# A change to a kernel

A Trainium2 kernel in raw Bass. Each change is traced through the code before it is run; then its result is given, and at the end why.

## The inputs

From the reference program:

~~~python
D_MODEL = 1024
BATCH = 1
SEQ = 2048
DEPTH = 1
CHUNK = 64
EPS = 1e-6
GLA_HEADS = 4
GLA_DK = D_MODEL // 2 // GLA_HEADS
GLA_DV = D_MODEL // GLA_HEADS
GLA_RANK = 16
GLA_TAU = 16.0
SWA_HD = 64
SWA_HEADS = D_MODEL // SWA_HD
SWA_KV_HEADS = max(SWA_HEADS // 8, 1)
WINDOW = 128
WINDOW_CHUNKS = max(WINDOW // CHUNK, 1)
ROPE_THETA = 10000.0
GLA_QK = GLA_HEADS * GLA_DK
GLA_V = GLA_HEADS * GLA_DV
SWA_Q = SWA_HEADS * SWA_HD
SWA_KV = SWA_KV_HEADS * SWA_HD
SPLITS = (GLA_QK, GLA_QK, GLA_V, GLA_RANK, GLA_V, SWA_Q, SWA_KV, SWA_KV, SWA_Q, D_MODEL, D_MODEL)
D_IN = GLA_QK + GLA_QK + GLA_V + GLA_RANK + GLA_V + SWA_Q + SWA_KV + SWA_KV + SWA_Q + D_MODEL + D_MODEL
kernel_name = "hybrid_gla_swa_sink_gated_merge"
_drawn_inputs = setup_inputs
def setup_inputs(seed: int = 0) -> dict:
    key = jax.random.key(seed)
    ks = jax.random.split(key, 16)
    f32 = jnp.float32
    x = jax.random.normal(ks[0], (BATCH, SEQ, D_MODEL), f32)
    offset = jax.random.randint(ks[1], (BATCH, 1), 0, 4096, dtype=jnp.int32)
    positions = (offset + jnp.arange(SEQ, dtype=jnp.int32)[None, :]).astype(jnp.int32)
    g_pre = 1.0 + 0.02 * jax.random.normal(ks[2], (DEPTH, D_MODEL), f32)
    w_in = jax.random.normal(ks[3], (DEPTH, D_MODEL, D_IN), f32) * D_MODEL ** -0.5
    w_decay_up = jax.random.normal(ks[4], (DEPTH, GLA_RANK, GLA_QK), f32) * GLA_RANK ** -0.5
    b_decay_up = 0.1 * jax.random.normal(ks[5], (DEPTH, GLA_QK), f32)
    g_gla = 1.0 + 0.02 * jax.random.normal(ks[6], (DEPTH, GLA_HEADS, GLA_DV), f32)
    attn_sinks = 0.5 * jax.random.normal(ks[7], (DEPTH, SWA_HEADS), f32)
    w_branch_gla = jax.random.normal(ks[8], (DEPTH, GLA_V, D_MODEL), f32) * GLA_V ** -0.5
    w_branch_swa = jax.random.normal(ks[9], (DEPTH, SWA_Q, D_MODEL), f32) * SWA_Q ** -0.5
    b_merge = 0.02 * jax.random.normal(ks[10], (DEPTH, 2 * D_MODEL), f32)
    w_out = jax.random.normal(ks[11], (DEPTH, D_MODEL, D_MODEL), f32) * D_MODEL ** -0.5
    g_post = 1.0 + 0.02 * jax.random.normal(ks[12], (DEPTH, D_MODEL), f32)
    return {"x": x, "positions": positions, "g_pre": g_pre, "w_in": w_in,
            "w_decay_up": w_decay_up, "b_decay_up": b_decay_up, "g_gla": g_gla,
            "attn_sinks": attn_sinks, "w_branch_gla": w_branch_gla, "w_branch_swa": w_branch_swa,
            "b_merge": b_merge, "w_out": w_out, "g_post": g_post}
def setup_inputs(seed=0):
    import zlib
    import numpy as np
    out = dict(_drawn_inputs(seed))
    spreads = {}
    factors = {'g_gla': 3.944, 'attn_sinks': 8.0, 'b_merge': 8.0, 'g_post': 4.081}
    for name, (base, spread) in spreads.items():
        noise = np.random.default_rng([zlib.crc32(name.encode()), seed]).standard_normal(out[name].shape)
        drawn = base * np.exp(spread * noise) if base else spread * noise
        out[name] = __import__('jax').numpy.asarray(drawn.astype(out[name].dtype))
    for name, factor in factors.items():
        out[name] = (out[name] * factor).astype(out[name].dtype)
    return out
~~~

## The kernel

This version passes the check below. Parts that the changes do not touch are left out, as marked.

~~~python
import numpy as np
import concourse.bass as bass
from concourse import mybir
from contextlib import ExitStack
from collections import namedtuple
P = 128
D = 1024
SEQ = 2048
SB = 1024
NSB = SEQ // SB
HT = SB // 2
NT = SB // P
KH = 4
HEADS_A, DK, DV = 4, 128, 256
CH = 64
HD = 64
RANK = 16
TAU = 16.0
EPS = 1e-6
# ... lines 20 to 22 left out
ORDER = ([("v", 0), ("qk", 0), ("v", 1)]
# ... lines 24 to 28 left out
NGS = len(ORDER)
NH = 29
PLAIN = 3
Group = namedtuple("Group", "n sb kind idx fast at size")
GROUPS = []
# ... lines 34 to 39 left out
NS = GROUPS[-1].at + GROUPS[-1].size
SLOT = [(g, i) for g in GROUPS for i in range(g.size)]
BASE = [GROUPS[sb * NGS].at for sb in range(NSB)]
# ... lines 43 to 61 left out
QUARTER = {"B11": 0, "B12": 1, "B21": 2, "B22": 3}
# ... lines 63 to 66 left out
    for _j, _name in enumerate(FAST_ORDER if _g.fast else PLAIN_ORDER if _g.n else FIRST_ORDER):
# ... lines 68 to 78 left out
for _sb in range(NSB):
    _h = H_SLOT[_sb]
    GA_SLOT.append(dict(A11=_h["A11"], A12=_h["S2"], A21=_h["S1"], A22=_h["S3"]))
    GB_SLOT.append(dict(A11=_h["A12"], A12=_h["A22"], A21=_h["S4"], A22=_h["A11"]))
    Y_SLOT.append(dict(A11=_h["S2"], A12=_h["S1"], A21=_h["S3"], A22=7))
    H_SLOT.append(dict(A11=_h["A22"], S2=_h["S4"], S1=_h["A11"], S3=_h["S2"], A12=_h["S1"], A22=_h["S3"],
                       S4=_h["A12"]))
QUARTERS = ("A11", "A12", "A21", "A22")
Fill = namedtuple("Fill", "n sb what name place load split free")
FILLS = []
def fill(sb, what, name, place, load, split, free):
    FILLS.append(Fill(len(FILLS), sb, what, name, place, load, split, free))
for _name in ("A11", "A12", "A21", "A22", "S1", "S2", "S4", "S3"):
    fill(0, "h", _name, H_SLOT[0][_name], -1, dict(S1=8, S2=12, S4=15, S3=8 * PLAIN - 1).get(_name, -1),
# ... lines 93 to 100 stand in the diff
        fill(_sb, "gb", _name, GB_SLOT[_sb][_name], _e + _load, _e + _split, _e + _free)
    if _sb + 1 < NSB:
        for _name, _load, _split, _free in (("A11", 60, 64, 59), ("S2", 61, 66, 62), ("S1", 68, 70, 63),
                                            ("S4", 70, 74, 58), ("S3", 76, 92, 90), ("A12", 78, 95, 91),
                                            ("A22", 96, 98, 94)):
            fill(_sb + 1, "h", _name, H_SLOT[_sb + 1][_name], _e + _load, _e + _split, _e + _free)
FILL_NO = {(f.sb, f.what, f.name): f.n for f in FILLS}
NHEAD = 8
# ... lines 109 to 111 left out
BLOB = 18
LR = (28, 29)
DECAY = {31 + 15 * t // 4: t for t in range(NT)}
KV = [GROUPS[sb * NGS + ORDER.index(("kvB", 0))].at for sb in range(NSB)]
# ... lines 116 to 122 stand in the diff
RB_JOB = 6
HPREP = {104 + 20 * j: j for j in range(KH)}
# ... lines 125 to 135 stand in the diff
        unit = 2.0 ** (np.floor(np.log2(abs(rest))) - 6)
        part = float(np.round(rest / unit) * unit)
        parts.append(part)
        rest -= part
    return parts + [float(np.float32(rest))]
COLS = dict(gpre=8, ggla=8, bmerge=16, gpost=8, inv_freq=1, half_pi=1, one=1, ind=2, ones=2, sinks=16)
# ... lines 142 to 157 left out
def build(nc, x, xq, w, wd, wlr, pos, cols, mats, out):
# ... lines 159 to 180 left out
    with ExitStack() as ctx:
# ... lines 182 to 199 left out
        tmp = [tile(f"tmp{n}", [P, HT], f32, tmp_at[n]) for n in range(2)]
# ... lines 201 to 239 left out
        ga = tile("ga", [P, 4, P], f32, m + 19 * K1)
# ... lines 241 to 246 left out
        acc = [tile(f"acc{n}", [P, HT], f32, m + 16 * K1 + 2 * K1 * n) for n in range(2)]
        tab = tile("tab", [P, 2, SB], f32, stage_at)
        v_tm = tile("v_tm", [P, 4, P], f32, stage_at + 16 * K1)
        rb = tile("rb", [P, 2, HT], f32, stage_at)
        x_tok = [tile(f"x_tok{n}", [P, D], f32, stage_at + 4 * K1 + 4 * K1 * n) for n in range(2)]
        hx = [tile(f"hx{n}", [P, HT], f32, stage_at + 4 * K1 + 2 * K1 * n) for n in range(7)]
# ... lines 253 to 256 left out
        keep = [tile(f"keep{n}", [P, 8, HT], f32, a_at[end[q]]) for n, q in enumerate(("A11", "A22"))]
        x_end = [tile("x_end0", [P, 8, HT], f32, a_at[end["S4"]]), tile("x_end1", [P, 8, HT], f32, stage_at)]
# ... lines 259 to 265 left out
        r_sm = tile("r_sm", [P, 10, NT], f32)
# ... lines 267 to 272 left out
        cs, c0 = {}, 0
# ... lines 274 to 277 left out
        pu = [ctx.enter_context(nc.psum_tensor(f"pu{b}", [P, HT], f32)) for b in range(3)]
        pm = [ctx.enter_context(nc.psum_tensor(f"pm{b}", [P, HT], f32)) for b in range(5)]
        def sem(name):
            return ctx.enter_context(nc.semaphore(name))
        const_in, pos_in, prep_in, tab_in, blob_in = (sem(n) for n in ("const_in", "pos_in", "prep_in", "tab_in",
                                                                       "blob_in"))
        xs_in = [sem(f"xs_in{q}") for q in range(4)]
        x_head_in = [sem(f"x_head_in{t}") for t in range(NT)]
        first_in = [sem(f"first_in{n}") for n in range(2)]
        raw_in = [sem(f"raw_in{n}") for n in range(2)]
        fill_ok = [sem(f"fill_in_ok{n}") for n in range(2)]
        ct_out = [sem(f"ct_out{n}") for n in range(4)]
        blob_out, tab_out, pad_out, vtm_out, gb_out, ga_out, h_out = (
            sem(n) for n in ("blob_out", "tab_out", "pad_out", "vtm_out", "gb_out", "ga_out", "h_out"))
        dw_out = [sem(f"dw_out{n}") for n in range(2)]
        swa_in = [sem(f"swa_in{n}") for n in range(2)]
        swa_v_in = [sem(f"swa_v_in{n}") for n in range(2)]
        swa_z_in = sem("swa_z_in")
        gla_in = [sem(f"gla_in{n}") for n in range(2)]
        gla_z_in = sem("gla_z_in")
        gate_in = [sem(f"gate_in{n}") for n in range(2)]
        ya_in = [sem(f"ya_in{n}") for n in range(2)]
        xt_in = [sem(f"xt_in{n}") for n in range(2)]
        hx_in = sem("hx_in")
        norm_in = [sem(f"norm_in{n}") for n in range(NORM_BUFS)]
        norm_out = [sem(f"norm_out{n}") for n in range(NORM_BUFS)]
        x_end_in = [sem(f"x_end_in{n}") for n in range(2)]
        end_out = sem("end_out")
        prod_ok, lr_ok, lg_ok, sf_ok, vtr_ok, sc_ok, pt_ok, pv_ok, tr_ok, up_ok, rd_ok, ot_ok, sum_ok, rb_ok = (
            sem(n) for n in ("prod_ok", "lr_ok", "lg_ok", "sf_ok", "vtr_ok", "sc_ok", "pt_ok", "pv_ok", "tr_ok",
                             "up_ok", "rd_ok", "ot_ok", "sum_ok", "rb_ok"))
# ... lines 309 to 315 stand in the diff
        c_ok = [sem(f"c_ok{n}") for n in range(4)]
        f_ok = [sem(f"f_ok{n}") for n in range(4)]
        plain_ok = sem("plain_ok")
        u2_ok, u4_ok, t3_ok, t1_ok, t2_ok, t4_ok, a_lo_d_ok, dve_seq, prep_d_ok, trig_ok, rstd_ok = (
            sem(n) for n in ("u2_ok", "u4_ok", "t3_ok", "t1_ok", "t2_ok", "t4_ok", "a_lo_d_ok", "dve_seq",
                             "prep_d_ok", "trig_ok", "rstd_ok"))
        h_ok, s_ok, lrk_lo_ok, log_ok, la_lo_ok, ntop_ok, p_ok, pt_d_ok, gb_ok = (
            sem(n) for n in ("h_ok", "s_ok", "lrk_lo_ok", "log_ok", "la_lo_ok", "ntop_ok", "p_ok", "pt_d_ok", "gb_ok"))
        kd_ok, st_ok, o_r_ok, ga_ok, ya_ok, yb_ok, y_ok, hx_ok, n_stt_ok = (
            sem(n) for n in ("kd_ok", "st_ok", "o_r_ok", "ga_ok", "ya_ok", "yb_ok", "y_ok", "hx_ok", "n_stt_ok"))
        w_lo_ok, a_lo_p_ok, y_lo_ok, acc_ok, n_add_ok, zero_ok, ones_ok, e_add_ok = (
            sem(n) for n in ("w_lo_ok", "a_lo_p_ok", "y_lo_ok", "acc_ok", "n_add_ok", "zero_ok", "ones_ok",
                             "e_add_ok"))
        def as_f32(ap):
            return ap.bitcast(f32)
        def flat(ap):
            return ap.rearrange("p a b -> p (a b)")
# ... lines 333 to 381 left out
        HEAD_PART = dict(A11=(xs[:, 0, :, :], h_ok, 4), A12=(xs[:, 1, :, :], h_ok, 8),
                         A21=(xs[:, 2, :, :], h_ok, 12), A22=(xs[:, 3, :, :], h_ok, 16),
# ... lines 384 to 387 left out
        def _(sp):
# ... lines 389 to 392 left out
            def load_fill(f):
# ... lines 394 to 402 left out
                if f.what == "ga":
# ... lines 404 to 411 left out
                    src = ga_d
                else:
                    sp.wait_ge(gb_out, 16 * 16 * (f.sb + 1))
                    src = gb_d
# ... lines 416 to 555 left out
            for s in range(NS + 10):
# ... lines 557 to 582 left out
                if r == BLOB:
                    if sb == 0:
# ... lines 585 to 587 left out
                        sp.wait_ge(a_lo_p_ok, FILL_NO[0, "h", "S2"] + 1)
                    else:
                        sp.wait_ge(prod_ok, BASE[1])
# ... lines 591 to 597 left out
                if s == KV[sb]:
                    if sb == 0:
                        sp.wait_ge(tab_out, 32)
                    f = FILL_NO[sb, "h", "S3" if sb == 0 else "A22"]
                    sp.wait_ge(a_lo_d_ok, f + 1)
                    sp.wait_ge(a_lo_p_ok, f + 1)
                    for k in range(2):
                        for c in range(4):
                            go(tab[c * 32:(c + 1) * 32, k, :], tab_d[k, :, sb * SB:(sb + 1) * SB], tab_in)
                if s - KV[sb] in (9, 11):
                    half = 1 if s - KV[sb] == 9 else 0
                    n = 2 * sb + 1 - half
# ... lines 610 to 617 stand in the diff
                if r - 8 in SWA:
                    job = SWA[r - 8]
                    n = 16 * sb + job
                    g, t = divmod(job, NT)
# ... lines 622 to 641 left out
                if sb == 0:
# ... lines 643 to 649 left out
                        go(x_tok[t % 2][:, :], x[SB + t * P:SB + (t + 1) * P, :], xt_in[t % 2])
                    if r + 4 in HPREP:
                        j = HPREP[r + 4]
                        sp.wait_ge(x_sq_ok, NT)
# ... lines 654 to 661 stand in the diff
                            go(h_d[name][:, j, :], hx[k][:, :], h_out)
                else:
                    if r + 4 in NORM:
                        c = NORM[r + 4]
# ... lines 666 to 670 left out
                        e_, half = c // 2, c % 2
                        go(n_raw[b][:, :], raw_d[e_ * P:(e_ + 1) * P, half * HT:(half + 1) * HT], norm_in[b])
                        go(n_x[b][:, :], xq[0, 2 * half + e_ % 2, :, e_ // 2, :], norm_in[b])
                    if r - 2 in NORM:
                        c = NORM[r - 2]
                        b = c % NORM_BUFS
                        e_, half = c // 2, c % 2
                        sp.wait_ge(n_add_ok, c + 1)
                        go(out[e_ * P:(e_ + 1) * P, half * HT:(half + 1) * HT], n_raw[b][:, :], norm_out[b])
                    if e == 65:
                        sp.wait_ge(prod_ok, YBASE[1] + 64)
                        for half in range(2):
# ... lines 683 to 693 stand in the diff
            for c in ct_out:
                sp.wait_ge(c, 16 * len(STORED))
            sp.wait_ge(pad_out, 32)
            sp.wait_ge(end_out, 16 * 16)
        @block.tensor
        def _(pe):
            tr = nc.tensor.transpose
            def mm(dst, weights, moving, start=True, stop=True, again=False):
                if again:
                    return nc.tensor.matmul(dst, weights, moving, start=start, stop=stop, skip_group_check=True)
                return nc.tensor.matmul(dst, weights, moving, start=start, stop=stop)
            def fill_ready(sb, what, name):
                n = FILL_NO[sb, what, name]
                pe.wait_ge(a_lo_d_ok, n + 1)
                pe.wait_ge(a_lo_p_ok, n + 1)
# ... lines 709 to 744 left out
            def product(s):
# ... lines 746 to 766 left out
                bank = pu[bank_of(g, i)]
# ... lines 768 to 770 left out
                for j in range(KH):
                    if g.kind == "out" and g.idx == 0:
                        pe.wait_ge(y_lo_ok, 16 * g.sb + 4 * j + QUARTERS.index(name) + 1)
                    for k, (wgt, tok) in enumerate(((w_hi, a_hi), (w_hi, a_lo), (w_lo, a_hi))):
                        ins = mm(bank[:, :], wgt[n][:, j, :], tok[place][:, j, :],
                                 start=begin and j == 0 and k == 0, stop=finish and j == KH - 1 and k == 2,
                                 again=g.fast)
                ins.then_inc(prod_ok, 1)
            def first_product(g, i, name, col, begin, finish):
                f = FILL_NO[0, "h", name]
                n, place = OPERAND_NO[0, col], H_SLOT[0][name]
                bank = pu[bank_of(g, i)]
# ... lines 783 to 822 left out
            def decay_sums(n):
                pe.wait_ge(la_lo_ok, n + 1)
                pe.wait_ge(dw_ok, n)
                pe.wait_ge(vtm_ok, 2 * (n // NT + 1))
                b = n % 2
                for k, part in enumerate((la_hi, la_lo)):
                    mm(pm[4][:, :], blob[:, LATER0:NBLOB], part[b][:, :], start=k == 0, stop=k == 1)
                for h in range(HEADS_A):
                    ins = mm(pm[b][:, 2 * h:2 * h + 2], log_a[b][:, h * DK:(h + 1) * DK], cs["ind"])
                ins.then_inc(sf_ok, 1)
# ... lines 833 to 911 left out
                ins.then_inc(ot_ok, 1)
            def out_sums(sb, half, bank):
                pe.wait_ge(acc_ok, 14 * sb + 12 + 2 * half)
                for t in range(4):
# ... lines 916 to 921 stand in the diff
                             .broadcast_to([P, P]), ident[:, :])
                ins.then_inc(rb_ok, 1)
            pe.wait_ge(const_in, 32)
            for s in range(NS):
# ... lines 926 to 929 left out
                if sb and r in (SUMS, SUMS + 1):
                    out_sums(sb - 1, r - SUMS, pm[4])
                if r in LR:
# ... lines 933 to 940 stand in the diff
                    value_transposes(sb, 0)
                if r - 4 in SWA:
                    prob_transposes(16 * sb + SWA[r - 4])
# ... lines 944 to 958 left out
                    out_transposes(16 * sb + GLA[r - 6])
                if s == NS - 2:
                    out_sums(NSB - 1, 0, pm[0])
# ... lines 962 to 969 stand in the diff
        def _(act):
            A = nc.scalar.activation
            seq = {"n": 0}
            def link(ins):
                seq["n"] += 1
                ins.then_inc(act_seq, 1)
                act.wait_ge(act_seq, seq["n"])
            def split_w(o):
                if o.name in QUARTER:
                    raw_there(act, o.g, QUARTER[o.name])
                    src = w_raw[o.g.n % 2][:, QUARTER[o.name], :]
                else:
                    done, src = {"T3": (t3_ok, t3), "T1": (t1_ok, t1), "T2": (t2_ok, t2), "T4": (t4_ok, t2)}[o.name]
                    act.wait_ge(done, fast_no(o.g) + 1)
                    src = src[:, :]
                if o.n >= NWB:
                    act.wait_ge(prod_ok, OPERANDS[o.n - NWB].end + 1)
                A(flat(w_hi[o.n % NWB][:, :, :]), src, ACT.Copy).then_inc(w_hi_ok, 1)
            def split_fill(f):
                if f.n >= NHEAD:
                    k = (f.n - NHEAD) % 2
                    act.wait_ge(fill_ok[k], 16 * ((f.n - NHEAD) // 2 + 1))
                    src = fill_in[k]
                else:
                    src, done, value = HEAD_PART[f.name]
# ... lines 995 to 1021 left out
            for s in range(NS + 10):
# ... lines 1023 to 1025 left out
                if s == PREP:
                    act.wait_ge(prep_in, 48)
                    A(wd_hi[:, :], wd_raw[:, :], ACT.Copy).then_inc(prep_a_ok, 1)
                    act.wait_ge(prep_d_ok, 1)
                    A(lr_w[:, :, 0:RANK], lr_raw[:, :, :], ACT.Copy).then_inc(prep_a_ok, 1)
                    A(later_f[:, :], later_raw[:, :], ACT.Copy).then_inc(prep_a_ok, 1)
                if s == TRIG_END:
                    act.wait_ge(trig_ok, TRIG)
                    A(tmp[1][:, :], tmp[0][:, :], ACT.Sin).then_inc(sin_ok, 1)
                    A(r_abs[:, :], r_abs[:, :], ACT.Sin, scale=-1.0, bias=cs["half_pi"]).then_inc(sin_ok, 1)
                if r in LR:
                    half = LR.index(r)
                    act.wait_ge(lr_ok, 2 * sb + half + 1)
                    if sb:
                        act.wait_ge(y_ok, 16 * sb)
                    A(lrk[0:96, half * HT:(half + 1) * HT], pm[half][0:96, :], ACT.Copy).then_inc(lrk_hi_ok, 1)
                if s == KV[sb] + 3:
                    act.wait_ge(tab_in, 16 * 8 * (sb + 1))
# ... lines 1044 to 1051 stand in the diff
                    A(log_a[n % 2][:, :], pm[4][:, :], ACT.Exp, scale=1.0 / TAU).then_inc(dw_ok, 1)
                if r - 2 in DECAY:
                    n = NT * sb + DECAY[r - 2]
                    act.wait_ge(log_ok, n + 1)
                    act.wait_ge(sf_ok, max(n - 1, 0))
                    A(la_hi[n % 2][:, :], log_a[n % 2][:, :], ACT.Copy).then_inc(la_hi_ok, 1)
                if r in DECAY:
                    n = NT * sb + DECAY[r]
# ... lines 1060 to 1064 left out
                    A(t_[:, :], t_[:, :], ACT.Ln, bias=cs["one"]).then_inc(soft_ok, 1)
                if s - KV[sb] in (7, 9):
# ... lines 1067 to 1070 left out
                    A(flat(v_tm[:, :, :]), pm[4][:, :], ACT.Copy, scale=0.25).then_inc(vtm_ok, 1)
                if r - 4 in SWA:
# ... lines 1073 to 1075 left out
                    A(flat(prob_t[:, 0:4, :]), pm[2][:, :], ACT.Copy).then_inc(pt_a_ok, 1)
# ... lines 1077 to 1116 left out
                if g and g.fast:
# ... lines 1118 to 1125 left out
                    if g.kind in ("zA", "zB"):
                        for tile_n, lag in ((3, 3), (0, 4), (2, 5), (1, 6)):
                            if i == lag:
# ... lines 1129 to 1138 left out
                                src = ct[tile_n] if tile_n else pu[0]
                                A(tmp[1 if tile_n < 2 else 0][:, :], src[:, :], ACT.Tanh,
                                  scale=0.5).then_inc(tanh_ok, 1)
                    elif g.kind in ("mA", "mB"):
                        e0 = 2 * g.idx + (8 if g.kind == "mB" else 0)
                        for tile_n, lag in ((3, 3), (0, 4), (2, 5), (1, 6)):
                            if i == lag:
# ... lines 1146 to 1150 left out
                                else:
                                    act.wait_ge(prod_ok, s + 1)
                                    ct_free(act, g, 0)
                                    A(ct[0][:, :], pu[0][:, :], ACT.Tanh, scale=0.5, bias=bias).then_inc(c_ok[0], 1)
                    elif i == 4:
# ... lines 1156 to 1159 left out
                        A(ct[0][:, :], pu[0][:, :], ACT.Copy).then_inc(c_ok[0], 1)
                elif g and ((g.n and i % 2) or (not g.n and i % 4 > 1)):
                    c = i // 2 if g.n else 2 * (i // 4) + i % 2
                    bank = pu[bank_of(g, i)]
                    if g.n < PLAIN:
                        act.wait_ge(prod_ok, s + 1)
                        ct_free(act, g, c)
                        A(ct[c][:, :], bank[:, :], ACT.Copy).then_inc(plain_ok, 1)
                    elif g.kind == "out":
                        act.wait_ge(prod_ok, s + 1)
                        half, e = c // 2, 2 * g.idx + c % 2
                        if e == 0:
                            act.wait_ge(y_ok, 16 * (g.sb + 1))
                            A(acc[half][:, :], bank[:, :], ACT.Square)
                        else:
# ... lines 1175 to 1181 stand in the diff
                            ct_free(act, g, c)
                            dst = ct[c][:, :]
                        A(dst, bank[:, :], ACT.Copy).then_inc(out_ok, 1)
                for c in range(4):
                    g = step(s, 2 * c + 2)
                    if g and g.kind == "yB":
                        number = 16 * g.sb + 4 * g.idx + c
                        act.wait_ge(y_ok, number + 1)
                        place = Y_SLOT[g.sb][QUARTERS[c]]
                        A(a_hi[place][:, g.idx, :], ct[c][:, :], ACT.Copy).then_inc(y_hi_ok, 1)
# ... lines 1192 to 1194 left out
        def _(dve):
            V = nc.vector
            TT, TS, STT = V.tensor_tensor, V.tensor_scalar, V.scalar_tensor_tensor
            seq = {"n": 0}
            prep = {"n": 0}
            def link(ins):
                seq["n"] += 1
                ins.then_inc(dve_seq, 1)
                dve.wait_ge(dve_seq, seq["n"])
# ... lines 1204 to 1215 left out
            def rstd(mean, t, y, done):
                link(TS(t.bitcast(i32), mean.bitcast(i32), 1, None, ALU.arith_shift_right))
                link(TS(y.bitcast(i32), t.bitcast(i32), -1, 0x5F3759DF, ALU.mult, ALU.add))
                for k in range(NEWTON):
                    link(STT(t, y, -0.5, mean, ALU.mult, ALU.mult))
                    link(TT(t, t, y, ALU.mult))
                    ins = STT(y, t, 1.5, y, ALU.add, ALU.mult)
                    if k == NEWTON - 1:
                        ins.then_inc(done, 1)
                    else:
                        link(ins)
            def split_fill(f):
                dve.wait_ge(a_hi_ok, 2 * f.n + 1)
                src = fill_in[(f.n - NHEAD) % 2] if f.n >= NHEAD else HEAD_PART[f.name][0]
# ... lines 1230 to 1235 stand in the diff
            def head_rstd(half):
                c = slice(4 * half, 4 * half + 4)
                bank = pm[2 * half]
                dve.wait_ge(sq_head_ok, 4 * half + 4)
                link(TS(bank[:, 0:4], r_sm[:, 8, c], 1.0 / D, EPS, ALU.mult, ALU.add))
                rstd(bank[:, 0:4], bank[:, 4:8], r_sm[:, 5, c], rstd_ok)
            def head_quarter(q):
# ... lines 1243 to 1245 left out
                for j in range(KH):
                    k = 2 * j + o
                    STT(xs[:, q, j, :], xs[:, q, j, :], cs["gpre"][:, k:k + 1], pm[2 * half + 1][:, :],
                        ALU.mult, ALU.mult).then_inc(h_ok, 1)
            def head_sum(name):
# ... lines 1251 to 1257 left out
                for f in fills:
                    dve.wait_ge(a_lo_d_ok, FILL_NO[0, "h", f] + 1)
                    dve.wait_ge(a_lo_p_ok, FILL_NO[0, "h", f] + 1)
                for part in range(2):
                    js = slice(2 * part, 2 * part + 2)
                    TT(flat(dst[:, js, :]), flat(a[:, js, :]), flat(b[:, js, :]), op).then_inc(s_ok, 1)
            def turn(g, half, o):
# ... lines 1265 to 1267 left out
                dve.wait_ge(cos_ok, 2 * (g.sb + 1))
# ... lines 1269 to 1277 left out
                TT(tmp[o][rows, :], x_[rows, :], tab[rows, 1, half * HT:(half + 1) * HT], ALU.mult)
                link(TT(x_[rows, :], x_[rows, :], pm[2 + half][rows, :], ALU.mult))
            def turned(g, half):
                x1, x2 = ct[2 * half], ct[2 * half + 1]
# ... lines 1282 to 1287 stand in the diff
            link(TS(nsink[:, :], cs["sinks"], -1.0, None, ALU.mult))
            head_rstd(0)
            head_quarter(0)
            split_fill(FILLS[0])
# ... lines 1292 to 1298 left out
            for s in range(NS + 10):
# ... lines 1300 to 1423 left out
                if r - 6 in GLA:
                    n = 16 * sb + GLA[r - 6]
                    pr = n % 16 // NT
# ... lines 1427 to 1430 left out
                    for e in range(4):
                        ins = STT(ga[:, e, :], pm[1][:, e * P:(e + 1) * P], gate_g[:, 4 * pr + e:4 * pr + e + 1],
                                  z_g[:, e, :], ALU.mult, ALU.mult)
                    ins.then_inc(ga_ok, 1)
# ... lines 1435 to 1454 stand in the diff
                    c = NORM[r]
                    b = c % NORM_BUFS
                    dve.wait_ge(norm_in[b], 32 * (c // NORM_BUFS + 1))
                    dve.wait_ge(rb_sb_ok, 4)
                    STT(n_raw[b][:, :], n_raw[b][:, :], cs["gpost"][:, c // 2:c // 2 + 1], rb[:, c % 2, :],
                        ALU.mult, ALU.mult).then_inc(n_stt_ok, 1)
                g, i = at(s)
                z = g is not None and g.kind in ("zA", "zB")
                if g and g.fast:
                    n = fast_no(g)
                    early = g.n % NGS == group_no(0, "kvB", 0) + 1
                    if i == 1:
                        dve.wait_ge(prod_ok, s + 1)
                        dve.wait_ge(p1_ok, n + 1)
                        TT(u2[:, :], u2[:, :], pu[1][:, :], ALU.add).then_inc(u2_ok, 1)
                    elif i == 2:
# ... lines 1471 to 1475 left out
                        TT(ct[3][:, :], u2[:, :], pu[2][:, :], ALU.add).then_inc(u4_ok, 1)
                    elif i == 3:
                        dve.wait_ge(prod_ok, s + 1)
                        dve.wait_ge(u4_ok, n + 1)
                        TT(ct[3][:, :], ct[3][:, :], pu[1][:, :], ALU.add).then_inc(c_ok[3], 1)
# ... lines 1481 to 1490 left out
                elif g and i % 2:
                    c = i // 2
                    number = 16 * g.sb + 4 * g.idx + c
                    bank = pu[bank_of(g, i)]
                    if g.kind in ("yA", "yB"):
# ... lines 1496 to 1503 left out
                        else:
# ... lines 1505 to 1507 left out
                            TT(ct[c][:, :], tmp[c % 2][:, :], ya[c % 2][:, :], ALU.add).then_inc(y_ok, 1)
                for half, o, lag in ((1, 1, 4), (1, 0, 5), (1, None, 6), (0, 0, 7), (0, 1, 8), (0, None, 9)):
                    g = step(s, lag)
                    if g and g.kind in ROPED:
                        if o is None:
                            turned(g, half)
                        else:
                            if lag == 4:
                                dve.wait_ge(acc_ok, 14 * g.sb)
                            turn(g, half, o)
                for tile_n, lag in ((3, 4), (0, 5), (2, 6), (1, 7)):
                    g = step(s, lag)
                    if g and g.kind in ("zA", "zB"):
# ... lines 1521 to 1523 left out
                        if tile_n:
                            STT(ct[tile_n][:, :], t_[:, :], 1.0, ct[tile_n][:, :], ALU.add, ALU.mult) \
                                .then_inc(f_ok[tile_n], 1)
                        else:
                            ct_free(dve, g, 0)
                            STT(ct[0][:, :], t_[:, :], 1.0, pu[0][:, :], ALU.add, ALU.mult).then_inc(c_ok[0], 1)
                if s in SPLIT_AT:
                    split_fill(SPLIT_AT[s])
                if s == NS - 2 or s == NS:
                    half = 0 if s == NS - 2 else 1
                    bank = pm[2 * half]
                    c = slice(4 * half, 4 * half + 4)
# ... lines 1536 to 1541 stand in the diff
                    for e in range(8):
# ... lines 1543 to 1552 stand in the diff
            TT = G.tensor_tensor
            def split_w(o):
                pool.wait_ge(w_hi_ok, o.n + 1)
                if o.name in QUARTER:
                    src = w_raw[o.g.n % 2][:, QUARTER[o.name], :]
                else:
                    src = {"T3": t3, "T1": t1, "T2": t2, "T4": t2}[o.name][:, :]
# ... lines 1560 to 1565 stand in the diff
                TT(flat(lo[:, 2:4, :]), flat(src[:, 2:4, :]), as_f32(flat(hi[:, 2:4, :])), ALU.subtract) \
                    .then_inc(a_lo_p_ok, 1)
            G.memset(zeros[:, :], 0.0).then_inc(zero_ok, 1)
            G.memset(state[:, :, :], 0.0).then_inc(zero_ok, 1)
# ... lines 1570 to 1577 left out
            for s in range(NS + 10):
# ... lines 1579 to 1583 left out
                for ahead, name in ((7, "T3"), (6, "T1"), (5, "T2"), (2, "T4")):
                    g, i = at(s + ahead)
                    if g and g.fast and i == 0 and not col_sums_on_vector(g):
                        col_sum_waits(pool, g, name)
                        col_sum(TT, g, name)
                for c in range(4):
                    g = step(s, 2 * c + 2)
                    if g and g.kind == "yB":
                        number = 16 * g.sb + 4 * g.idx + c
                        pool.wait_ge(y_hi_ok, number + 1)
                        place = Y_SLOT[g.sb][QUARTERS[c]]
                        TT(a_lo[place][:, g.idx, :], ct[c][:, :], as_f32(a_hi[place][:, g.idx, :]), ALU.subtract) \
                            .then_inc(y_lo_ok, 1)
# ... lines 1597 to 1602 stand in the diff
                        pool.wait_ge(acc_ok, 14 * g.sb + adds)
                        TT(acc[half][:, :], acc[half][:, :], tmp[c % 2][:, :], ALU.add).then_inc(acc_ok, 1)
                if sb and r in NORM:
                    c = NORM[r]
                    b = c % NORM_BUFS
                    pool.wait_ge(n_stt_ok, c + 1)
                    TT(n_raw[b][:, :], n_raw[b][:, :], n_x[b][:, :], ALU.add).then_inc(n_add_ok, 1)
# ... lines 1610 to 1616 stand in the diff
TRIG = 20
INS = ["x", "xq", "w", "wd", "wlr", "pos", "cols", "mats"]
def kernel(x, positions, g_pre, w_in, w_decay_up, b_decay_up, g_gla, attn_sinks,
           w_branch_gla, w_branch_swa, b_merge, w_out, g_post):
# ... lines 1621 to 1623 left out
    first = dict(qA=0, kA=512, vA=1024, lr=2048, zA=2064, qB=3088, kB=4112, vB=4240, zB=4368, mA=5392, mB=6416)
    w = np.zeros((NGS, P, 4, KH, P), np.float32)
    f = np.arange(HD // 2)
    for n, (kind, j) in enumerate(ORDER):
        src = {"yA": wa, "yB": wb, "out": wo}.get(kind, w_in)
        two = np.arange(2 * P).reshape(2, P)
        if kind == "qk":
            part = np.stack([first["qA"] + j * DK + np.arange(DK), first["kA"] + j * DK + np.arange(DK)])
        elif kind == "v":
            part = first["vA"] + j * 2 * P + two
        elif kind == "qB":
            part = np.stack([np.concatenate([first["qB"] + (4 * j + h) * HD + o * (HD // 2) + f for h in range(4)])
                             for o in range(2)])
        elif kind == "kvB":
            part = np.stack([np.concatenate([first["kB"] + h * HD + o * (HD // 2) + f for h in range(2)]
                                            + [first["vB"] + o * HD + np.arange(HD)]) for o in range(2)])
        elif kind in ("zA", "zB", "mA", "mB"):
            part = first[kind] + j * 2 * P + two
        else:
            part = j * 2 * P + two
# ... lines 1644 to 1678 left out
~~~

## The check

Each version is built for the chip and then run in the instruction-level simulator with its race detector on. The run must end, and the outputs must be finite and agree with the reference within bounds. A version can fail by a data race, a semaphore race, a deadlock, NaN or inf, wrong values, a read of memory that it has not written, or a refusal by the build. The simulator fills memory that was never written with NaN and refuses most reads of bytes that still belong to an earlier tile.

## Change 1, to the kernel above

~~~diff
--- before.py
+++ after.py
@@ -93,8 +93,8 @@
          8 * PLAIN - 2 if _name == "S3" else -1)
 for _sb in range(NSB):
     _e = YBASE[_sb]
-    for _name, _load, _split, _free in (("A11", -10, -6, -7), ("A12", -9, -5, -6), ("A21", -1, 1, -5),
-                                        ("A22", 0, 2, -4)):
+    for _name, _load, _split, _free in (("A11", -10, -6, -7), ("A12", -9, -5, -6), ("A21", -3, 0, -5),
+                                        ("A22", -2, 1, -4)):
         fill(_sb, "ga", _name, GA_SLOT[_sb][_name], _e + _load, _e + _split, _e + _free)
     for _name, _load, _split, _free in (("A11", 8, 11, -3), ("A12", 11, 14, -2), ("A21", 14, 17, -1),
                                         ("A22", 17, 27, 26)):
@@ -116,7 +116,7 @@
 SWA = {69 + 4 * n: n for n in range(16)}
 SWA_Z = {first + (4 if n else 6): n for first, n in SWA.items()}
 GLA = {135 + 4 * n: n for n in range(16)}
-SUMS = 6
+SUMS = 9
 SQUARES = {78 + 2 * t: t for t in range(NT)}
 RSTD = 94
 RB = {97: 0, 101: 1}
@@ -125,11 +125,15 @@
 NORM = {104 + 5 * x: x for x in range(16)}
 GATE_BUFS = 2
 NORM_BUFS = 3
+END_P = ([0, 1, 2, 3, 4], [0, 1, 2, 3, 4, 5])
+END_D = ([7, 5, 6], [6, 7])
 def col_sums_on_vector(g):
-    return True
+    return g.n % NGS <= 9
 def rel(s):
     sb = 1 if s >= BASE[1] else 0
-    return sb, s - BASE[sb]
+    return sb, s - BASE[sb] + sb * (8 * PLAIN - 7 * PLAIN)
+def low_on_vector(f):
+    return (f.what == "h" and f.sb > 0) or (f.what == "ga" and f.name[1] == "2")
 def two_pi_parts(n):
     rest, parts = 2 * np.pi, []
     for _ in range(n - 1):
@@ -309,7 +313,7 @@
         w_hi_ok, p1_ok, tanh_ok, a_hi_ok, y_hi_ok, sq_head_ok, prep_a_ok, sin_ok, lrk_hi_ok, act_seq = (
             sem(n) for n in ("w_hi_ok", "p1_ok", "tanh_ok", "a_hi_ok", "y_hi_ok", "sq_head_ok", "prep_a_ok",
                              "sin_ok", "lrk_hi_ok", "act_seq"))
-        cos_ok = sem("cos_ok")
+        cos_ok, sq_end_ok = sem("cos_ok"), sem("sq_end_ok")
         soft_ok, la_hi_ok, dw_ok, vtm_ok, exp_ok, pt_a_ok, vt_ok, o_sq_ok, o_n_ok, out_ok, rb_sb_ok, x_sq_ok = (
             sem(n) for n in ("soft_ok", "la_hi_ok", "dw_ok", "vtm_ok", "exp_ok", "pt_a_ok", "vt_ok", "o_sq_ok",
                              "o_n_ok", "out_ok", "rb_sb_ok", "x_sq_ok"))
@@ -610,8 +614,8 @@
                     sp.wait_ge(vtm_ok, n + 1)
                     t0 = CH + sb * SB + half * HT
                     go(vb_d[t0:t0 + HT, :].rearrange("(t p) c -> p t c", p=P), v_tm[:, :, :], vtm_out)
-                if r - 5 in DECAY:
-                    t = DECAY[r - 5]
+                if r - 6 in DECAY:
+                    t = DECAY[r - 6]
                     sp.wait_ge(dw_ok, NT * sb + t + 1)
                     t0 = sb * SB + t * P
                     go(dw_d[t0:t0 + P, :], log_a[t % 2][:, :], dw_out[t % 2])
@@ -654,8 +658,8 @@
                         sp.wait_ge(h_out, 16 * 7 * j)
                         for q in range(4):
                             go(hx[q][:, :], xq[1, q, :, j, :], hx_in)
-                    if r - 3 in HPREP:
-                        j = HPREP[r - 3]
+                    if r - 8 in HPREP:
+                        j = HPREP[r - 8]
                         for n, (name, k) in enumerate((("A11", 0), ("A12", 1), ("S3", 2), ("A22", 3), ("S1", 4),
                                                        ("S2", 5), ("S4", 6))):
                             sp.wait_ge(hx_ok, 8 * j + 8)
@@ -683,11 +687,11 @@
                             for o in range(2):
                                 go(x_end[half][:, o:8:2, :], xq[1, 2 * half + o], x_end_in[half])
             for half in range(2):
-                for e_ in range(8):
-                    if half == 0 or e_ % 2:
-                        sp.wait_ge(n_add_ok, 16 + (8 + e_ // 2 if half else e_) + 1)
+                for e_ in END_P[half] + END_D[half]:
+                    if e_ in END_P[half]:
+                        sp.wait_ge(n_add_ok, 16 + len(END_P[0]) * half + END_P[half].index(e_) + 1)
                     else:
-                        sp.wait_ge(e_add_ok, e_ // 2 + 1)
+                        sp.wait_ge(e_add_ok, len(END_D[0]) * half + END_D[half].index(e_) + 1)
                     go(out[e_ * P:(e_ + 1) * P, SB + half * HT:SB + (half + 1) * HT], keep[half][:, e_, :], end_out)
             for b in range(NORM_BUFS):
                 sp.wait_ge(norm_out[b], 16 * len(range(b, 16, NORM_BUFS)))
@@ -916,6 +920,15 @@
                     c = 2 * (4 * half + t)
                     ins = mm(bank[:, c:c + 2], acc[half][:, t * P:(t + 1) * P], cs["ones"])
                 ins.then_inc(sum_ok, 1)
+            def end_sums(last):
+                if last:
+                    pe.wait_ge(sq_end_ok, 1)
+                else:
+                    pe.wait_ge(acc_ok, 14 * NSB - 1)
+                bank, src = (pm[4], tmp[1]) if last else (pm[2], acc[1])
+                for t in range(4):
+                    ins = mm(bank[:, 2 * t:2 * t + 2], src[:, t * P:(t + 1) * P], cs["ones"])
+                ins.then_inc(sum_ok, 1)
             def spread_rstd(bank, half, width):
                 for t in range(4):
                     ins = mm(bank[:, t * P:(t + 1) * P], r_sm[:, 5, 4 * half + t:4 * half + t + 1]
@@ -933,8 +946,8 @@
                     low_rank(sb, LR.index(r))
                 if r in DECAY:
                     decay_logits(NT * sb + DECAY[r])
-                if r - 4 in DECAY:
-                    decay_sums(NT * sb + DECAY[r - 4])
+                if r - 5 in DECAY:
+                    decay_sums(NT * sb + DECAY[r - 5])
                 if s - KV[sb] == 7:
                     value_transposes(sb, 1)
                 if s - KV[sb] == 9:
@@ -962,8 +975,9 @@
                 if s == NS - 1:
                     pe.wait_ge(rstd_ok, 5)
                     spread_rstd(pm[1], 0, 4)
+                    end_sums(False)
                 product(s)
-            out_sums(NSB - 1, 1, pm[2])
+            end_sums(True)
             pe.wait_ge(rstd_ok, 6)
             spread_rstd(pm[3], 1, 4)
         @block.scalar
@@ -1044,8 +1058,8 @@
                     act.wait_ge(st_ok, 16 * sb)
                     for half in range(2):
                         A(pm[2 + half][:, :], tab[:, 0, half * HT:(half + 1) * HT], ACT.Copy).then_inc(cos_ok, 1)
-                if r - 4 in DECAY:
-                    n = NT * sb + DECAY[r - 4]
+                if r - 5 in DECAY:
+                    n = NT * sb + DECAY[r - 5]
                     act.wait_ge(sf_ok, n + 1)
                     A(decay_s[:, :, n % NT, :], pm[n % 2][:, 0:8].rearrange("p (h c) -> p h c", h=HEADS_A), ACT.Exp,
                       scale=1.0 / TAU)
@@ -1175,7 +1189,9 @@
                             number = 4 * g.idx + c
                             adds = sum(1 for m in range(number - 1) if m not in (0, 2)) if number > 2 else 0
                             act.wait_ge(acc_ok, 14 * g.sb + adds)
-                            A(tmp[c % 2][:, :], bank[:, :], ACT.Square)
+                            ins = A(tmp[c % 2][:, :], bank[:, :], ACT.Square)
+                            if s == NS - 1:
+                                ins.then_inc(sq_end_ok, 1)
                         if g.sb == NSB - 1:
                             dst = keep[half][:, e, :]
                         else:
@@ -1230,6 +1246,11 @@
                 hi, lo = a_hi[f.place], a_lo[f.place]
                 TT(flat(lo[:, 0:2, :]), flat(src[:, 0:2, :]), as_f32(flat(hi[:, 0:2, :])), ALU.subtract) \
                     .then_inc(a_lo_d_ok, 1)
+                if low_on_vector(f):
+                    dve.wait_ge(a_hi_ok, 2 * f.n + 2)
+                    dve.wait_ge(a_lo_p_ok, f.n)
+                    TT(flat(lo[:, 2:4, :]), flat(src[:, 2:4, :]), as_f32(flat(hi[:, 2:4, :])), ALU.subtract) \
+                        .then_inc(a_lo_p_ok, 1)
             def col_sums(g, name):
                 col_sum_waits(dve, g, name)
                 col_sum(TT, g, name)
@@ -1282,6 +1303,11 @@
                 rows = slice(0, HD) if g.kind == "kvB" else slice(0, P)
                 TT(x1[rows, :], x1[rows, :], tmp[1][rows, :], ALU.subtract).then_inc(f_ok[2 * half], 1)
                 TT(x2[rows, :], x2[rows, :], tmp[0][rows, :], ALU.add).then_inc(f_ok[2 * half + 1], 1)
+            def end_add(half, e):
+                k = keep[half][:, e, :]
+                dve.wait_ge(x_end_in[half], 32)
+                dve.wait_ge(n_stt_ok, 16 + 8 * half + e + 1)
+                TT(k, k, x_end[half][:, e, :], ALU.add).then_inc(e_add_ok, 1)
             dve.wait_ge(const_in, 32)
             TS(gate_g[:, :], cs["ggla"], 0.25 * DK ** -0.5, None, ALU.mult)
             TS(half_b[:, :], cs["bmerge"], 0.5, None, ALU.mult)
@@ -1435,20 +1461,23 @@
                 if sb == 0:
                     for j in range(KH):
                         first = {v: k for k, v in HPREP.items()}[j]
-                        if r == first - 1:
+                        if r in range(first - 1, first + 3):
+                            q = r - first + 1
+                            k = 2 * j + q % 2
                             dve.wait_ge(hx_in, 16 * 4 * (j + 1))
                             dve.wait_ge(rb_sb_ok, 2)
-                            for q in range(4):
-                                k = 2 * j + q % 2
-                                STT(hx[q][:, :], hx[q][:, :], cs["gpre"][:, k:k + 1], rb[:, q // 2, :],
-                                    ALU.mult, ALU.mult).then_inc(hx_ok, 1)
-                        if r == first:
+                            STT(hx[q][:, :], hx[q][:, :], cs["gpre"][:, k:k + 1], rb[:, q // 2, :],
+                                ALU.mult, ALU.mult).then_inc(hx_ok, 1)
+                        if r == first + 3:
                             dve.wait_ge(hx_ok, 8 * j + 4)
                             TT(hx[4][:, :], hx[2][:, :], hx[3][:, :], ALU.add).then_inc(hx_ok, 1)
+                        if r == first + 4:
+                            dve.wait_ge(hx_ok, 8 * j + 5)
                             TT(hx[2][:, :], hx[0][:, :], hx[2][:, :], ALU.subtract).then_inc(hx_ok, 1)
-                        if r == first + 1:
+                        if r == first + 5:
                             dve.wait_ge(hx_ok, 8 * j + 6)
                             TT(hx[5][:, :], hx[4][:, :], hx[0][:, :], ALU.subtract).then_inc(hx_ok, 1)
+                        if r == first + 6:
                             dve.wait_ge(hx_ok, 8 * j + 7)
                             TT(hx[6][:, :], hx[1][:, :], hx[5][:, :], ALU.subtract).then_inc(hx_ok, 1)
                 elif r in NORM:
@@ -1534,19 +1563,25 @@
                     bank = pm[2 * half]
                     c = slice(4 * half, 4 * half + 4)
                     dve.wait_ge(sum_ok, 2 * (NSB - 1) + half + 1)
-                    link(TS(bank[:, 16:20], bank[:, 8 * half:8 * half + 8:2], 1.0 / D, EPS, ALU.mult, ALU.add))
+                    part = r_sm[:, 9, c] if half else bank[:, 16:20]
+                    link(TS(part, bank[:, 0:8:2], 1.0 / D, EPS, ALU.mult, ALU.add))
+                    if half:
+                        dve.wait_ge(sum_ok, 2 * NSB + 1)
+                        link(STT(bank[:, 16:20], pm[4][:, 0:8:2], 1.0 / D, part, ALU.mult, ALU.add))
                     rstd(bank[:, 16:20], bank[:, 20:24], r_sm[:, 5, c], rstd_ok)
+                    if half:
+                        for e in END_D[0][1:]:
+                            end_add(0, e)
                 if s == NS - 1 or s == NS:
                     half = 0 if s == NS - 1 else 1
                     dve.wait_ge(rb_ok, 6 + half + 1)
+                    dve.wait_ge(out_ok, 16 * NSB - 2 + 2 * half)
                     for e in range(8):
                         k = keep[half][:, e, :]
                         STT(k, k, cs["gpost"][:, e:e + 1], pm[2 * half + 1][:, :], ALU.mult, ALU.mult) \
                             .then_inc(n_stt_ok, 1)
-                        if half and e % 2 == 0:
-                            dve.wait_ge(x_end_in[half], 32)
-                            dve.wait_ge(n_stt_ok, 16 + 8 * half + e + 1)
-                            TT(k, k, x_end[half][:, e, :], ALU.add).then_inc(e_add_ok, 1)
+                    for e in END_D[half][:1 + half]:
+                        end_add(half, e)
         @block.gpsimd
         def _(pool):
             G = nc.gpsimd
@@ -1560,6 +1595,9 @@
                 TT(flat(w_lo[o.n % NWB][:, :, :]), src, as_f32(flat(w_hi[o.n % NWB][:, :, :])), ALU.subtract) \
                     .then_inc(w_lo_ok, 1)
             def split_fill(f):
+                if low_on_vector(f):
+                    return
+                pool.wait_ge(a_lo_p_ok, f.n)
                 pool.wait_ge(a_hi_ok, 2 * f.n + 2)
                 src = fill_in[(f.n - NHEAD) % 2] if f.n >= NHEAD else HEAD_PART[f.name][0]
                 hi, lo = a_hi[f.place], a_lo[f.place]
@@ -1597,6 +1635,8 @@
                     g = step(s, 2 * c + 1)
                     if g and g.kind == "out" and 2 * g.idx + c % 2:
                         number = 4 * g.idx + c
+                        if g.sb == NSB - 1 and number == 15:
+                            continue
                         adds = sum(1 for m in range(number) if m not in (0, 2))
                         half = c // 2
                         pool.wait_ge(out_ok, 16 * g.sb + number + 1)
@@ -1610,7 +1650,7 @@
                 if s == NS - 1 or s == NS:
                     half = 0 if s == NS - 1 else 1
                     pool.wait_ge(x_end_in[half], 32)
-                    for e in range(half, 8, 1 + half):
+                    for e in END_P[half]:
                         pool.wait_ge(n_stt_ok, 16 + 8 * half + e + 1)
                         TT(keep[half][:, e, :], keep[half][:, e, :], x_end[half][:, e, :], ALU.add) \
                             .then_inc(n_add_ok, 1)
~~~

### Trace

1. Hunks in order.
   - ga fills: A21 load/split -1/1 becomes -3/0, and A22 0/2 becomes -2/1 (`fill_in`, `a_hi`, `a_lo`). `SUMS` goes 6 to 9.
   - `END_P`/`END_D` are added, `col_sums_on_vector` changes, `rel` adds 3 in block 1, and `low_on_vector` is new.
   - New semaphore `sq_end_ok`.
   - SP: decay store at r-6, hx stores at r-8, final stores reordered.
   - PE: `end_sums` (pm[2], pm[4]), `decay_sums` at r-5.
   - ACT: decay Exp at r-5, `sq_end_ok` on the last Square.
   - DVE: upper low halves of some fills, `end_add`, hx work spread out, two-part last sum with `r_sm` row 9, a wait on `out_ok`.
   - Pool: fills skipped, add number 15 skipped, final adds over `END_P`.

2. Shift by 3. The constant says the first three groups take 8 slots in block 0 and 7 in block 1, so from group 3 on, slot and r now line up in both blocks. `out_sums(sb - 1, r - SUMS, pm[4])` with r = s-BASE+3 and 9 gives s = BASE+6, the old slot. r starts at 3 in block 1, and no printed table or shifted lookup has a key that low, so none is skipped.

3. Can a ga load stand in SP's queue before the store it needs? Job 15 is at r = 195 and its `STT(ga...)` at 201. YBASE in block 1 lies 3 nearer BASE than in block 0. With YBASE at r = y in the new numbering, the A21 load is y-3 in both blocks. Before, block 1 loaded at its old r of (y-3)-1 = y-4, and that ran. The new load is one step later relative to the GLA jobs; A22 moves from y-3 to y-2. The store keeps its r offset, so it stays ahead of the load.

4. Does `fill_in` still alternate safely? Loads -10, -9, -3, -2 and splits -6, -5, 0, 1 rise in fill order. A21 reuses A11's buffer at -3, after -6; A22 reuses A12's at -2, after -5. gb A11 loads at 8, after A21's split at 0. Free points -5 and -4 precede splits 0 and 1.

5. Two engines now increment `a_lo_p_ok`. Both writers hold `wait_ge(a_lo_p_ok, f.n)` before the TT that makes it f.n+1, so increment k+1 follows k whichever engine issues it. DVE also waits `a_hi_ok >= 2f+2`, which the Pool version used; that carries ACT's free wait before `a_lo` is overwritten. For f = 7 to 8 the value goes 8 to 9. A Pool fill after a DVE fill waits for DVE's increment, and DVE's split waits on `a_lo_p_ok` only for earlier splits, so no cycle forms between the two.

6. Decay: slots are 31, 34, 38, 42, 46, 49, 53, 57. PE sums go to 36, 39, 43, ..., 62. `decay_logits(n+1)` preceded `decay_sums(n)` before (same iteration at gap 4, printed first) and still does; n+2 is at least 7 later. ACT: dw(0) is at 36, and `la_hi` for n=1 at 36 stands after it in the loop. `la_hi` for n=2 at 40 needs sf_ok 1, issued at 36. At gap 4, Ln(n+1) now precedes Exp(n), an order gap 3 already had. The SP store at r+6 precedes reuse of the same `log_a` at least 7 slots later. `vtm_ok >= 2` needs KV+9 before the sums: the old sums at 35 bound KV[0] to 24 (a group start), so KV+9 is r 33 at most in both blocks, before 36.

7. hx for j=0, first=104: q = 0..3 at 103..106, hx_ok 1..4; at 107 wait 4, hx4; at 108 wait 5, hx2 overwritten after hx4 read it; at 109 wait 6, hx5; at 110 wait 7, hx6, hx_ok 8. SP stores at 112 on 8. The next load at 120 waits `h_out` 112. For j=3: 163..170, store at 172. All in order.

8. Column sums after group 9 run on Pool. The printed Pool loop calls `col_sum_waits(pool, g, name)` then `col_sum(TT, g, name)`. Question: can Pool's `t3_ok` increment overtake DVE's at the handover? ACT's `split_w` waits on that count, and Pool's split waits on `w_hi_ok`. If the wait helper guards reuse of t3 by those readers, the older increment is already seen. The helper's lines are left out, as is the DVE condition; nothing printed shows an omission.

9. Last squares. For number 15 ACT waits 14+12 = 26, so add 13 has read tmp[1]; then it squares and increments `sq_end_ok`. Pool skips 15, leaving 14+13 = 27 = `14 * NSB - 1`. `end_sums(False)` at NS-1 waits 27; number 14 is produced at NS-3 and added at NS-3, independent of product NS-1. acc[1] plus tmp[1] is the full half, and EPS enters once. `sum_ok` runs 2, 3, 4, 5; DVE waits 4 and then 5.

10. Operands: `STT(bank[:, 16:20], pm[4]..., part)` has one PSUM tensor and one SBUF tensor, respecting the Trainium skill's PSUM page, which allows a VectorE instruction one PSUM tensor input. `part` = r_sm[:, 9, 4:8] fits [P, 10, NT], is written first and linked. PE may write pm[4] while DVE reads pm[2]: different banks, hence no collision. DVE touches pm[4] only after sum_ok 5. Row 9's older users are left out.

11. Final adds. `n_stt_ok` reaches 24, then 32. DVE order is (0,7), (0,5), (0,6), (1,6), (1,7), giving e_add_ok 1..5; SP expects 1,2,3 then 3+1, 3+2. Pool gives 16+1..5, then 16+5+1..6; SP's formula matches. Coverage is 5+3 and 6+2, and 16 stores meet `16 * 16`. `out_ok` waits are 30 and 32: numbers to 13 for half 0, all for half 1. `end_add` waits for its own STT and for x_end.

12. Can the tail lock? PE at NS-1 needs rstd_ok 5 from DVE at NS-2, then acc 27. DVE at NS-1 needs rb_ok 7, incremented before `end_sums(False)`. DVE at NS needs sum_ok 5, from ACT's NS-1 square and PE; neither waits on DVE's NS work.

13. Weighing: no printed line leads to a fault. The riskiest new access is PE's read of tmp[1] in `end_sums(True)`, closed by `pe.wait_ge(sq_end_ok, 1)` and by no later writer. The remaining doubt is the left-out wait helper for Pool's column sums and row 9 of `r_sm`. The forecast is a pass.

Verdict before the run: it passes the check (chance of passing: 75 in 100).

### Result

The version passed the check. It also gave the right result on a Trainium2 chip.

## Why change 1 passed

A near version failed with a data race:

~~~text
RaceCondition: Single-core race (core 0)
READ(keep1_175) without proper synchronization with prior op WRITE(keep1_175) which is Activation instruction #1482, but this READ is only synchronized with Activation instructions through #1481.
Prior Instruction I-16911 : ACT Activation out=[dt.float32@keep1_175_set+3584:[[4096, 128], [1, 512]]] in=[dt.float32@pu2_set:[[512, 128], [1, 512]], 0, 1, 0] func=ActivationFunctionType.Copy  update:S[out_ok]++1
[cut]
~~~

From that version to this one:

~~~diff
--- before.py
+++ after.py
@@ -926,11 +926,8 @@
                 else:
                     pe.wait_ge(acc_ok, 14 * NSB - 1)
+                bank, src = (pm[4], tmp[1]) if last else (pm[2], acc[1])
                 for t in range(4):
-                    c = 2 * (4 + t)
-                    src = tmp[1] if last else acc[1]
-                    ins = mm(pm[2][:, c:c + 2], src[:, t * P:(t + 1) * P], cs["ones"], start=not last, stop=last,
-                             again=True)
-                if last:
-                    ins.then_inc(sum_ok, 1)
+                    ins = mm(bank[:, 2 * t:2 * t + 2], src[:, t * P:(t + 1) * P], cs["ones"])
+                ins.then_inc(sum_ok, 1)
             def spread_rstd(bank, half, width):
                 for t in range(4):
@@ -1567,5 +1564,9 @@
                     c = slice(4 * half, 4 * half + 4)
                     dve.wait_ge(sum_ok, 2 * (NSB - 1) + half + 1)
-                    link(TS(bank[:, 16:20], bank[:, 8 * half:8 * half + 8:2], 1.0 / D, EPS, ALU.mult, ALU.add))
+                    part = r_sm[:, 9, c] if half else bank[:, 16:20]
+                    link(TS(part, bank[:, 0:8:2], 1.0 / D, EPS, ALU.mult, ALU.add))
+                    if half:
+                        dve.wait_ge(sum_ok, 2 * NSB + 1)
+                        link(STT(bank[:, 16:20], pm[4][:, 0:8:2], 1.0 / D, part, ALU.mult, ALU.add))
                     rstd(bank[:, 16:20], bank[:, 20:24], r_sm[:, 5, c], rstd_ok)
                     if half:
@@ -1575,4 +1576,5 @@
                     half = 0 if s == NS - 1 else 1
                     dve.wait_ge(rb_ok, 6 + half + 1)
+                    dve.wait_ge(out_ok, 16 * NSB - 2 + 2 * half)
                     for e in range(8):
                         k = keep[half][:, e, :]
~~~

The place most easily broken is DVE's final scaling of `keep[1][:, 7, :]`. ACT fills it with `A(dst, bank[:, :], ACT.Copy).then_inc(out_ok, 1)`, issued after the last Square.

In the passing kernel above, Pool's add for number 15 waited `out_ok` for 32. The chain `acc_ok`, `sum_ok`, `rstd_ok`, `rb_ok` carried that Copy to DVE. Change 1 skips this add, and `end_sums(True)` waits only `sq_end_ok`, which the Square raises. So `rb_ok` 8 proves the Square complete and says nothing of the Copy behind it.

The line that restores the order is `dve.wait_ge(out_ok, 16 * NSB - 2 + 2 * half)`, 32 for half 1 and 30 for half 0.

The near version lacks it. Its message names the Copy, #1482, into `keep1_175` at +3584, which is 7*512, so e = 7, with the reader synchronized only through #1481, likely the Square. The message does not print the reader; it is likely DVE's `STT(k, k, ...)`. The rule, that a reader on another engine must be ordered after a compute write's own increment or that of a later compute instruction, or after an explicit drain, on the writer's engine, fits the message. The new bank split and the `sum_ok` counts do not touch this order.

The trace in hindsight. The forecast was right. Step 11 holds the deciding count: `out_ok` 30 covers number 13 and 32 covers number 15. It checks the numbers only; it does not say that skipping number 15 removed the old path from the Copy to DVE. Step 13 names PE's read of tmp[1] as riskiest, while the near run failed on keep1. Step 8 rested on the left-out wait helper, step 5's remark about ACT's free wait on left-out lines, and step 10 left row 9's older users open. The pass settles these for the checker, and the correct chip result shows no harm in that run.

To carry over. When a change drops the last link of a semaphore chain and signals from an earlier instruction on the same engine, list every buffer whose readers relied on that chain, and check that each writer at or after the new signal is still waited for.
